# A change to a kernel

A Trainium2 kernel in raw Bass. Each change is traced through the code before it is run; then its result is given, and at the end why.

## The inputs

From the reference program:

~~~python
D_MODEL = 1024
BATCH = 1
SEQ = 256
DEPTH = 2
DEC_BATCH = 8
DEC_SEQ = 1
PAST_LEN = 1024
PAGE_SIZE = 128
BRANCH_W = D_MODEL // 2
HEAD_DIM = 64
ROPE_THETA = 500000.0
EPS = 1e-6
NEG = -1e30
FORCE = 1e9
Q_BLOCK = 128
HG_HEADS = 4
HG_K = BRANCH_W // HG_HEADS
HG_V = BRANCH_W // HG_HEADS
HG_CHUNK = 64
DSA_HEADS = BRANCH_W // HEAD_DIM
DSA_KV_HEADS = 2
IDX_HEADS = 8
IDX_DIM = 64
DSA_TOPK = 256
NSA_HEADS = BRANCH_W // HEAD_DIM
NSA_KV_HEADS = 2
CMP_BLOCK = 32
CMP_STRIDE = 16
CMP_HIDDEN = HEAD_DIM
SEL_BLOCK = 64
SEL_TOPN = 16
WINDOW = 512
DSA_KV_W = DSA_KV_HEADS * HEAD_DIM
NSA_KV_W = NSA_KV_HEADS * HEAD_DIM
IN_SPLITS = (
    HG_HEADS * HG_K, HG_HEADS * HG_K, HG_HEADS * HG_V, BRANCH_W,
    DSA_HEADS * HEAD_DIM, DSA_KV_W, DSA_KV_W, IDX_HEADS * IDX_DIM, IDX_DIM, IDX_HEADS, BRANCH_W,
    NSA_HEADS * HEAD_DIM, NSA_KV_W, NSA_KV_W, NSA_KV_W, NSA_KV_W, NSA_KV_W, NSA_KV_W, NSA_HEADS * 3, BRANCH_W,
    D_MODEL, D_MODEL, D_MODEL,
)
def setup_inputs(seed: int = 0) -> dict:
    key = jax.random.key(seed)
    ks = jax.random.split(key, 20)
    nrm = lambda k, shape, scale: scale * jax.random.normal(k, shape, jnp.float32)
    n_pages = PAST_LEN // PAGE_SIZE
    n_used = DEC_BATCH * n_pages
    n_phys = n_used + (n_used + 3) // 4
    page_table = jax.random.permutation(ks[2], n_phys)[:n_used].reshape(DEC_BATCH, n_pages).astype(jnp.int32)
    wc = min(WINDOW, PAST_LEN)
    return {
        'x_prompt': nrm(ks[0], (BATCH, SEQ, D_MODEL), 1.0),
        'x_sample': nrm(ks[1], (DEC_BATCH, DEC_SEQ, D_MODEL), 1.0),
        'cache_kv': nrm(ks[3], (DEPTH, n_phys, PAGE_SIZE, CACHE_W), 1.0),
        'page_table': page_table,
        'state_win': nrm(ks[4], (DEPTH, DEC_BATCH, wc, WIN_W), 1.0),
        'state_hgrn': nrm(ks[5], (DEPTH, DEC_BATCH, HG_HEADS, HG_K, HG_V), 0.3),
        'norm_g': 1.0 + nrm(ks[6], (DEPTH, D_MODEL), 0.02),
        'w_in': nrm(ks[7], (DEPTH, D_MODEL, IN_COLS), D_MODEL ** -0.5),
        'hgrn_lb_logits': nrm(ks[8], (DEPTH, HG_HEADS * HG_K), 0.5),
        'hgrn_onorm_g': 1.0 + nrm(ks[9], (DEPTH, HG_HEADS * HG_V), 0.02),
        'dsa_qk_norm_g': 1.0 + nrm(ks[10], (DEPTH, 2, HEAD_DIM), 0.02),
        'dsa_idx_k_norm_g': 1.0 + nrm(ks[11], (DEPTH, IDX_DIM), 0.02),
        'nsa_qk_norm_g': 1.0 + nrm(ks[12], (DEPTH, 4, HEAD_DIM), 0.02),
        'nsa_cmp_pe': nrm(ks[13], (DEPTH, 2, CMP_BLOCK, HEAD_DIM), 0.1),
        'nsa_cmp_w1': nrm(ks[14], (DEPTH, 2, CMP_BLOCK * HEAD_DIM, CMP_HIDDEN), (CMP_BLOCK * HEAD_DIM) ** -0.5),
        'nsa_cmp_b1': nrm(ks[15], (DEPTH, 2, CMP_HIDDEN), 0.01),
        'nsa_cmp_w2': nrm(ks[16], (DEPTH, 2, CMP_HIDDEN, HEAD_DIM), CMP_HIDDEN ** -0.5),
        'w_branch': nrm(ks[17], (DEPTH, 3, BRANCH_W, D_MODEL), BRANCH_W ** -0.5),
        'w_out': nrm(ks[18], (DEPTH, D_MODEL, D_MODEL), D_MODEL ** -0.5),
    }
def setup_inputs(seed=0):
    import zlib
    import numpy as np
    out = dict(_drawn_inputs(seed))
    spreads = {}
    factors = {'hgrn_onorm_g': 5.776,
     'dsa_qk_norm_g': 7.088,
     'dsa_idx_k_norm_g': 6.094,
     'nsa_qk_norm_g': 4.405,
     'nsa_cmp_pe': 5.228,
     'nsa_cmp_b1': 43.758}
    for name, (base, spread) in spreads.items():
        noise = np.random.default_rng([zlib.crc32(name.encode()), seed]).standard_normal(out[name].shape)
        drawn = base * np.exp(spread * noise) if base else spread * noise
        out[name] = jnp.asarray(drawn.astype(out[name].dtype))
    for name, factor in factors.items():
        out[name] = (out[name] * factor).astype(out[name].dtype)
    return out
~~~

## The kernel

This version passes the check below. Parts that the changes do not touch are left out, as marked.

~~~python
import numpy as np
import concourse.bass as bass
from concourse import mybir
from contextlib import ExitStack
F32 = mybir.dt.float32
I32 = mybir.dt.int32
ALU = mybir.AluOpType
ACT = mybir.ActivationFunctionType
AXX = mybir.AxisListType.X
D = 1024
LP = 256
NS = 8
LT = LP + NS
DEPTH = 2
PAST = 1024
PAGE = 128
NPG = PAST // PAGE
BW = D // 2
HD = 64
NH = 8
KD = D // 128
TOPK_P, TOPK_S = 64, 256
CB, CS = 32, 16
NCP = (LP - CB) // CS + 1
NCS = (PAST - CB) // CS + 1
SB = 64
NSEL = PAST // SB + 1
WIN = 512
CW = 832
NEG, FORCE, TAKEN = -1e30, 1e9, -3e38
EPS = 1e-6
SCALE = HD ** -0.5
ROWS = NS * NH
NU = 5
NW = NS * NU
ST = CS // 2
NBLK = PAST // CS
NPB = LP // CS
C_HQ, C_HF, C_HI, C_HG = 0, 512, 1024, 1536
C_DQ, C_DK, C_IQ, C_IK, C_DG = 2048, 2560, 2816, 3328, 3400
C_NQ, C_NCK, C_NSK, C_NWK, C_NBG, C_NG, C_MA = 3912, 4424, 4680, 4936, 5192, 5216, 5728
Z_IQ, Z_DQ, Z_NQ, Z_IK, Z_DK, Z_NCK, Z_NSK, Z_NWK, Z_NCV, Z_IW, Z_NBG, Z_DV, Z_NSV, Z_HQ = (
    0, 4, 8, 12, 13, 14, 15, 16, 17, 18, 19, 20, 21, 24)
NZ = 28
def _pair(name, col, z, g, kind="T"):
    segs = [(col + 128 * g, 128), (col + 256 + 128 * g, 128)]
    return (name, segs, [(kind, z + 2 * g, 0, 128), (kind, z + 2 * g + 1, 128, 128)])
SLABS = [
# ... lines 49 to 67 left out
PAIRS = ("iq", "dq", "nq", "g1", "g2")
GROUPS = {"iq": (Z_IQ, 4, False, None), "k": (Z_IK, 5, True, [2, 1, 4, 5, 6]),
          "dq": (Z_DQ, 4, True, [0] * 4), "nq": (Z_NQ, 4, True, [3] * 4)}
FRONT = ["iq0", "iq1", "ikw", "rot iq", "dkv", "n1", "n2", "n3", "dq0", "ss k", "dq1", "rot k", "nq0", "ss dq", "nq1", "rot dq"]
SQUARES = {GROUPS[n][0] + i: (b, i, n) for n, b in (("k", 0), ("dq", 1), ("nq", 0)) for i in range(GROUPS[n][1])}
BACK = ["hf0", "hf1", "hq0", "hq1", "hi0", "hi1"]
GATES = ["g00", "g01", "g10", "g11", "g20", "g21"]
GATE_JOBS = [(n, j) for n in GATES for j in range(2)]
GATE_SLABS = [(f"m{_a}{i}", "mix", _a, i) for _a in range(3) for i in range(4)]
GATE_SLABS += [(f"b{_a}{i}", "branch", _a, i) for _a in range(3) for i in range(2)]
NMIX = 3 * KD
OUT_SLABS = [(f"o{i}", "out", 0, i) for i in range(4)]
SLAB_OF = {s[0]: s for s in SLABS}
STREAM = ([n for n in FRONT + BACK + GATES if n in SLAB_OF] + [s[0] for s in GATE_SLABS] + [s[0] for s in OUT_SLABS])
NSLOT = 3
def slab_dmas(name):
    if name in SLAB_OF:
        return len(SLAB_OF[name][1]) * (2 if name[:2] in PAIRS else 1)
    if name[0] == "b":
        return 1 if name[1] == "0" else 2
    return 1
SLOT_AT, SLOT_USES, SLOT_DMAS = {}, [0] * NSLOT, [0] * NSLOT
# ... lines 90 to 94 left out
JOB_AT, LAST_JOB, NJOB = {}, {}, 0
# ... lines 96 to 102 left out
LAST_USE = {}
# ... lines 104 to 106 left out
LAST_IN_SLOT = {SLOT_AT[_n][0]: _n for _n in STREAM}
CONST = {}
# ... lines 109 to 115 left out
NCONST = _off
NFIRST = 4 * 128
# ... lines 118 to 163 left out
def branch_gate_rows():
    m = np.zeros((24, 3, 4, 128), np.float32)
    for h in range(NH):
        for c in range(3):
            m[h * 3 + c, c, h % 4, (h // 4) * HD:(h // 4 + 1) * HD] = 1
    return m.reshape(24, 12 * 128)
def hybrid_step(nc, x_prompt, x_sample, cache_kv, page_table, state_win, state_hgrn, norm_g, w_in,
# ... lines 171 to 174 left out
    with ctx:
        def sb(name, shape, dt=F32):
            return ctx.enter_context(nc.sbuf_tensor(name, shape, dt))
        def sem(name):
            return ctx.enter_context(nc.semaphore(name))
# ... lines 180 to 186 left out
        Y = sb("Y", [128, 3, 4, LT])
        QF = sb("QF", [128, 3, 64])
        QC = sb("QC", [128, 2, NS * (ROWS + NH)])
# ... lines 190 to 193 left out
        NQ = PAST // 4
# ... lines 195 to 213 left out
        st = sb("st", [128, 64])
        spare = sb("spare", [128, 1])
        epsb = sb("epsb", [128, 1])
        sa = sb("sa", [128, 48])
        ARENA = 30680
        arena = sb("arena", [128, ARENA])
        def at(off, *shape, rows=128):
            n = int(np.prod(shape))
            assert off + n <= ARENA, (off, shape)
            v = arena[0:rows, off:off + n]
            if len(shape) == 2:
                v = v.rearrange("p (a b) -> p a b", a=shape[0])
            if len(shape) == 3:
                v = v.rearrange("p (a b c) -> p a b c", a=shape[0], b=shape[1])
            if len(shape) == 4:
                v = v.rearrange("p (a b c d) -> p a b c d", a=shape[0], b=shape[1], c=shape[2])
            return v
        Z = at(0, NZ, LT)
# ... lines 232 to 234 left out
        VD = at(18208, NS, 128)
        HSQ = at(26528, 4 * LT)
        HO = at(25472, 4, LT)
        HV = at(10656, 3, BW)
        RL = at(12192, 2, 384)
        acc = at(12960, 384)
        msk = at(13728, 384)
        QI = at(13344, 4 * 80)
        iwS = at(13664, NS)
        ikst = at(14112, 2, NPG, 2 * HD)
        RI = at(14112, PAST // 2)
# ... lines 246 to 249 left out
        SQ = (at(18208, 5, LT), at(22168, 4, LT))
        T1 = at(19528, 5, LT)
        T2 = at(20848, 5, LT)
        S = at(14112, NS, 4, 128)
        E_ = at(18208, 4, LP)
        D_ = at(19232, 4, LP)
        M_ = at(20256, 2, 1024)
# ... lines 257 to 259 left out
        AT = at(25472, 3, 4, 128)
        SX = (at(18208, 2, 512), at(19232, 2, 1024))
        PT = (at(21280, 2, 512), at(16128, 2, 1024))
        OC = at(22816, 3, 4, LP)
        SC = at(25888, 2, NH, NCP)
        XP = at(12192, 2, ST, 2 * NPB + 2)
# ... lines 266 to 270 left out
        PTC = at(10656, NH, LP)
        nbs = at(14112, LT)
        gsel = at(14376, 12, 128)
        V = at(0, NS, NPG, 2, 128)
        cT = at(8192, 2, 2, ST, 4 * NBLK)
        Vw = at(16384, NS, 4, 128)
        kst = at(18432, 4, 2, 512)
        kws = at(22528, 2, 4, 128)
        KT = at(23552, 2, 512)
        hbd = at(24576, 8, NCS)[0:HD]
        hsd = at(25080, 8, NCS)[0:HD]
        hid = at(25584, 2, 2, 2, NCS)[0:HD]
        ckd = at(26088, NS, NCS)
        CV = at(26592, NS, 128)
        so = at(27616, 3, 128)
        o3 = at(28000, 4, 4, NS)
        PTc = at(28128, ROWS)
        sc4 = at(28192, 64)
        dr = at(28256, 64)
        pn8 = at(28320, 3 * ROWS)[0:NS]
        PTcx = at(28512, NS * (ROWS + NH))[0:NCS]
        SS = at(20480, PAST + 8)
        SW = at(21512, WIN + 8)
        PTd = at(22032, 20, ROWS)
        PTx = (at(23312, 20, ROWS), at(24592, 20, ROWS))
        mix_at = [at(5280 + LT * d, LT) for d in range(KD)] + [at(27584 + LT * d, LT) for d in range(KD)]
        mix_at += [at(30408, LT)] + [at(29088 + LT * d, LT) for d in range(5)] + [at(9000 + LT * d, LT) for d in range(2)]
        raw = (at(5280, KD * LT), at(27584, KD * LT), at(29088, 6 * LT))
        sig = (at(0, KD * LT), at(KD * LT, KD * LT))
        sig_at = [at(LT * n, LT) for n in range(2 * KD)] + mix_at[2 * KD:]
        mT = at(6336, KD, LT)
        mtmp = at(8448, 2, LT)
        spill = nc.dram_tensor("spill", [2, 128, KD * LT], F32, kind="Internal").ap()
        xr = at(24000, 2, D)
        xsr = at(26048, D)[0:NS]
        SQX = at(18208, KD, LT)
        rstd = at(23500, LT)
        def K(name, rows=128):
            o, w = CONST[name]
            return cst[0:rows, o:o + w]
        ident, head_ones, ones, rot = K("ident"), K("head_ones"), K("ones"), K("rot")
        lvl = K("levels").rearrange("p (l t) -> p l t", l=8).bitcast(I32)
        causal = K("causal")
        ps = ctx.enter_context(nc.psum_tensor("ps", [128, 8, 512], F32))
        all_steps = []
        class Steps:
            def __init__(self, name, steps, lead=0):
                self.sem, self.steps, self.done, self.lead = sem(name), list(steps), 0, lead
                self.n = len(self.steps)
                all_steps.append(self)
            def __call__(self, r, step):
                return r * self.n + (self.steps.index(step) + 1 + self.lead * self.n)
            def before(self, r, step):
                assert self.lead
                return r * self.n + (self.steps.index(step) + 1)
            def mark(self, step):
                assert self.steps[self.done % len(self.steps)] == step, (step, self.steps, self.done)
                self.done += 1
                return 1
        consts_in, x_in, pages_in, small_in = sem("consts_in"), sem("x_in"), sem("pages_in"), sem("small_in")
        w1_in = sem("w1_in")
        S_in, gsel_in, v_in = sem("S_in"), sem("gsel_in"), [sem(f"v_in{i}") for i in range(2)]
        slab_in = [sem(f"slab_in{i}") for i in range(NSLOT)]
        ik_in = [[sem(f"ik_in{u}{i}") for i in range(2)] for u in range(2)]
        page_in = [[sem(f"page_in{i}{e}") for e in range(2)] for i in range(4)]
        win_in, rows_out, hg_out, hs_out, y_out, win_out = ([sem(f"win_in{i}") for i in range(2)], sem("rows_out"), sem("hg_out"), sem("hs_out"), sem("y_out"),
                                                    sem("win_out"))
        init_done, windows = sem("init_done"), sem("windows")
        x_ready = sem("x_ready")
        first_in, lb_in = sem("first_in"), sem("lb_in")
        nx_p = Steps("nx_p", [f"xT {k}" for k in range(KD)])
        nx_v = Steps("nx_v", [f"x {k}" for k in range(KD)])
        lb_v, lb_a = sem("lb_v"), sem("lb_a")
        proj_ready, proj_free = sem("proj_ready"), sem("proj_free")
        norm_a = Steps("norm_a", [f"sq {k}" for k in range(KD)] + ["rstd"])
        norm_v = Steps("norm_v", ["small"] + [f"hT {k}" for k in range(KD)])
        norm_p = Steps("norm_p", ["small", "sum"])
        y_p = Steps("y_p", [f"y {k}" for k in range(KD)] + ["ys"])
        y_a = Steps("y_a", ["y 0", "y 1"])
        y_v = Steps("y_v", ["y 0", "y 1", "ys"])
        grp_a = Steps("grp_a", ["sq k", "rs k", "sq dq", "rs dq", "sq nq", "rs nq"])
        grp_p = Steps("grp_p", ["rot iq", "ss k", "rot k", "ss dq", "rot dq", "ss nq", "rot nq"])
        grp_v = Steps("grp_v", ["zr iq", "zn k", "zr k", "zn dq", "zr dq", "zn nq", "zr nq"])
        rows_p = Steps("rows_p", ["rows"])
        rows_a = Steps("rows_a", ["rows"])
        pidx_p = Steps("pidx_p", ["iw"] + [f"dot {h}" for h in range(NH)])
        pidx_a = Steps("pidx_a", ["iw"] + [f"relu {h}" for h in range(NH)])
        pidx_v = Steps("pidx_v", [f"acc {h}" for h in range(NH)] + ["mask"])
        sidx_v = Steps("sidx_v", ["qf", "iwd", "iws", "new", "flat", "left out"])
        sidx_p = Steps("sidx_p", ["iwb", "flat"])
        sidx_a = Steps("sidx_a", ["new", "relu"])
        skey_p = Steps("skey_p", ["T 0", "dot 0", "T 1", "T 2", "dot 1", "dot 2", "T 3", "dot 3"], lead=1)
        skey_a = Steps("skey_a", [f"T {u}" for u in range(4)])
        LV = list(range(9))
        hg_a = Steps("hg_a", ["gates", "ln"] + [f"e {i}" for i in LV] + ["far", "o", "kfT", "kd", "sfin", "od", "odT", "sq", "ln ss", "rs"])
        hg_v = Steps("hg_v", ["f", "d 0"] + sum([[f"d {i + 1}"] * (i < 8) + [f"m {i}"]
                     + ([f"a {i - 1}"] if i else ["a diag"]) * (i <= 7) for i in LV], []) + ["fq", "vd", "dqk", "sn 0", "sn 1"])
        hg_p = Steps("hg_p", ["a diag"] + [f"a {i}" for i in range(8)] + ["o", "kfT", "kd", "sfin", "qk", "od", "kv 0", "odT", "kv 1", "ss"])
        GH = [(t, g) for t in range(2) for g in range(2)]
        mx_p = Steps("mx_p", [f"m {n}" for n in range(NMIX)])
        mx_a = Steps("mx_a", [f"m {n}" for n in range(NMIX)])
# ... lines 372 to 386 left out
        GR = list(range(NS // 2))
# ... lines 388 to 401 left out
        HEADS = (0, 4, 1, 5, 2, 6, 3, 7)
# ... lines 403 to 407 left out
        def values(a, t):
            return (row[:, t, 128:256], row[:, t, 704:832], wrow[:, t, 128:256])[a]
        def slab_view(name):
            slot = SLOT_AT[name][0]
            k = 4 if name[0] == "b" else KD
            return slab[:, slot, :].rearrange("p (k c) -> p k c", k=k)
# ... lines 414 to 440 left out
        def blocks_of(s, k, u):
            return cT[halves[u], s // 2 % 2, :, :, :].rearrange("p v t (g b n) -> p v g b n t", g=2, b=2)[:, :, :, s % 2, 16 * k:16 * k + 16, :]
        def pairs_of(bank, g, u):
            return ps[halves[g], bank, :].rearrange("p (v n t u) -> p v n t u", v=2, t=ST, u=2)[:, :, :, :, u]
        def key_and_selected(pg, c):
            return bass.AP(pg.tensor, pg[:, c:c + 128].offset, [pg.ap[0], [576, 2], [1, 128]], runtime_checks=pg.runtime_checks)
        def page_numbers(engine, odd):
            return {(s, i): engine.value_load(pt[0:1, s * NPG + i:s * NPG + i + 1], min_val=0, max_val=cache_kv.shape[1] - 1)
                    for s in range(NS) for i in range(odd, NPG, 2)}
        def page_rows(l, page):
            return cache_kv[bass.ds(l, 1), bass.ds(page, 1), :, :].rearrange("a b p c -> p (a b) c")[:, 0]
        def load_index_keys(engine, l, pair, pages):
            u = pair % 2
            engine.wait_ge(skey_p.sem, skey_p(l, f"T {pair - 2}") if pair >= 2 else skey_p.before(l, f"T {pair + 2}"))
            for i in range(NPG):
                for h in range(2):
                    if (2 * pair + h, i) in pages:
                        engine.dma_start(ikst[:, u, i, h * HD:h * HD + HD], page_rows(l, pages[2 * pair + h, i])[:, 256:320])\
                            .then_inc(ik_in[u][i % 2], 16)
        def load_keys(engine, l, s, odd, pages):
            for k in range(4):
                u = s * 4 + k
                pg = page_rows(l, pages[s, 2 * k + odd])
                if s:
                    engine.wait_ge(pg_p.sem, pg_p(l, f"T {(s - 1) * NU + k}"))
                engine.dma_start(kst[:, u % 4, odd, 0:128], pg[:, 0:128]).then_inc(page_in[u % 4][odd], 16)
                engine.dma_start(kst[:, u % 4, odd, 128:512], pg[:, 320:704]).then_inc(page_in[u % 4][odd], 16)
        def load_values(engine, l, s, odd, pages):
            for k in range(4):
                pg = page_rows(l, pages[s, 2 * k + odd])
                engine.dma_start(V[:, s, 2 * k + odd, :, :], key_and_selected(pg, 128)).then_inc(v_in[odd], 16)
        def first_keys(engine, l, odd, pages):
            engine.wait_ge(at_p.sem, at_p(l, "o 21"))
            load_keys(engine, l, 0, odd, pages)
            load_values(engine, l, 0, odd, pages)
        def window_values(engine, l, s):
            sw = state_win[l, s].rearrange("(t p) c -> p t c", t=4)
            engine.dma_start(Vw[:, s, :, :], sw[:, :, 128:256]).then_inc(v_in[1], 16)
        @block.sync
        def _(sp):
# ... lines 481 to 484 left out
            def small_loads(l):
                l1 = bass.ds(l, 1)
                sp.dma_start(norm_row, norm_g[l1, :].rearrange("a (k p) -> (a k) p", k=KD)).then_inc(small_in, 16)
                sp.dma_start(gho[:, :], hgrn_onorm_g[l1, :].rearrange("a (h v) -> v (a h)", h=4)).then_inc(small_in, 16)
                sp.dma_start(gains_row[0:2, :], dsa_qk_norm_g[l1].rearrange("a g d -> (a g) d")).then_inc(small_in, 16)
                sp.dma_start(gains_row[2:3, :], dsa_idx_k_norm_g[l1]).then_inc(small_in, 16)
                sp.dma_start(gains_row[3:7, :], nsa_qk_norm_g[l1].rearrange("a g d -> (a g) d")).then_inc(small_in, 16)
                sp.dma_start(pe_row, nsa_cmp_pe[l1].rearrange("a k s d -> s (a k) d")).then_inc(small_in, 16)
                sp.dma_start(b1[0:HD, :], nsa_cmp_b1[l1].rearrange("a k d -> d (a k)")).then_inc(small_in, 16)
                for i, (kv, c) in enumerate(((0, 0), (0, HD), (1, 0))):
                    sp.dma_start(w2[:, i, c:c + HD], nsa_cmp_w2[l, kv]).then_inc(small_in, 16)
            sp.wait_ge(init_done, 2)
            small_loads(0)
            for l in range(DEPTH):
# ... lines 499 to 588 left out
        def _(pool):
# ... lines 590 to 593 left out
            nc.gpsimd.memset(HVs, 0.0)
            pool.drain().then_inc(init_done, 1)
            pool.wait_ge(pages_in, 16)
            pages = page_numbers(pool, 1)
# ... lines 598 to 625 left out
                    pool.wait_ge(mx_a.sem, mx_a(l, f"m {8 * a + 7}"))
                    if l:
                        pool.wait_ge(back_in[a], l * 16)
                    pool.dma_start(spill[a], raw[a]).then_inc(spill_out[a], 16)
                    if a == 0:
                        first_keys(pool, l, 1, pages)
                        window_values(pool, l, 0)
                pool.wait_ge(cp_v.sem, cp_v(l, "prompt done"))
                pool.wait_ge(rows_out, l * 96 + 96)
                for s in range(NS):
                    if s:
                        load_keys(pool, l, s, 1, pages)
                    if s == 2:
                        pool.wait_ge(spill_out[0], l * 16 + 16)
                    if s in (2, 4, 6):
                        load_values(pool, l, s // 2, 1, pages)
                        window_values(pool, l, s // 2)
                pool.wait_ge(dc_p.sem, dc_p(l, "h 3"))
                for s in range(4, NS):
                    load_values(pool, l, s, 1, pages)
                    window_values(pool, l, s)
            pool.wait_ge(rows_out, DEPTH * 96)
            pool.wait_ge(win_out, DEPTH * 16)
            pool.wait_ge(hg_out, DEPTH * 16)
            pool.wait_ge(hs_out, DEPTH * 16)
        def is_T(job):
            return job[0] not in "VS"
        @block.tensor
        def _(pe):
            mm = nc.tensor.matmul
            pe.wait_ge(first_in, 16)
            pe.wait_ge(init_done, 2)
            def small_transposes(l):
                pe.wait_ge(small_in, l * 160 + 160)
                nc.tensor.transpose(ps[:, 7, 0:71], small_row[0:71, :], ident[0:71, 0:71]).then_inc(norm_p.sem, norm_p.mark("small"))
            def sum_squares(l, k):
                pe.wait_ge(norm_a.sem, norm_a(l, f"sq {k}"))
                last = mm(ps[:, 6, 0:LT], ones, SQX[:, k, :], start=(k == 0), stop=(k == KD - 1))
                if k == KD - 1:
                    last.then_inc(norm_p.sem, norm_p.mark("sum"))
            pe.wait_ge(x_in, 48)
            for k in range(KD):
                c = slice(k * 128, k * 128 + 128)
                for t in range(2):
                    nc.tensor.transpose(ps[:, k, t * 128:t * 128 + 128], xr[:, t, c], ident)
                nc.tensor.transpose(ps[:, k, LP:LT], xsr[:, c], ident[0:NS, 0:NS]).then_inc(nx_p.sem, nx_p.mark(f"xT {k}"))
            pe.wait_ge(nx_v.sem, nx_v(0, f"x {KD - 1}"))
            small_transposes(0)
            for k in range(KD):
                sum_squares(0, k)
            pe.sem_inc(skey_p.sem, skey_p.n)
            for l in range(DEPTH):
                def project(name, only=None):
                    slot, use, dmas = SLOT_AT[name]
                    v = slab_view(name)
                    pe.wait_ge(slab_in[slot], (l * SLOT_DMAS[slot] + dmas) * 16)
                    jobs = SLAB_OF[name][2]
                    for j, job in enumerate(jobs):
                        if only not in (None, j):
                            continue
                        n = JOB_AT[name, j]
                        pe.wait_ge(proj_free, l * NJOB + (n + 1))
                        if is_T(job):
                            for k in range(KD):
                                if n == 0:
                                    pe.wait_ge(norm_v.sem, norm_v(l, f"hT {k}"))
                                last = mm(ps[0:job[3], n % 2, 0:LT], v[:, k, job[2]:job[2] + job[3]], hT[:, k, :], start=(k == 0), stop=(k == KD - 1))
                            last.then_inc(proj_ready, 1)
                        elif job[0] == "S":
                            heads = [slab_view(f"hi{i // 2}")[:, :, 128 * (i % 2):128 * (i % 2) + 128] for i in range(4)]
                            for k in range(KD):
                                for i in range(4):
                                    last = mm(ps[eight[i], n % 2, 0:128], hT[:, k, seq_cols], heads[i][:, k, :], start=(k == 0), stop=(k == KD - 1))
                            last.then_inc(proj_ready, 1)
                        else:
                            o, width = job[2], job[3]
                            for t in range(2):
                                for k in range(KD):
                                    last = mm(ps[:, n % 2, t * 256:t * 256 + width], hT[:, k, t * 128:t * 128 + 128],
                                              v[:, k, o:o + width], start=(k == 0), stop=(k == KD - 1))
                            last.then_inc(proj_ready, 1)
                            if job[1] == "hv":
                                continue
                            pe.wait_ge(proj_free, l * NJOB + (n + 2))
                            for k in range(KD):
                                last = mm(ps[0:NS, (n + 1) % 2, 0:width], hT[:, k, seq_cols], v[:, k, o:o + width],
                                          start=(k == 0), stop=(k == KD - 1))
                            last.then_inc(proj_ready, 1)
                def group(step):
                    kind, name = step.split()
                    z, n, normed, _ = GROUPS[name]
                    if name == "iq" and l == 0:
                        pe.wait_ge(consts_in, 16)
                    if kind == "ss":
                        prev = {"k": "iq", "dq": "k", "nq": "dq"}[name]
                        pe.wait_ge(grp_a.sem, grp_a(l, f"sq {name}"))
# ... lines 722 to 765 left out
                def dots(n):
                    if n >= 2:
                        pe.wait_ge(pidx_a.sem, pidx_a(l, f"relu {n - 2}"))
                    h = HEADS[n]
                    r, j, bank = halves[h // 4], h % 4, 4 + n % 2
                    mm(ps[:, bank, 0:128], Z[r, Z_IQ + j, 0:128], Z[r, Z_IK, 0:128], start=True, stop=True)
                    mm(ps[:, bank, 128:384], Z[r, Z_IQ + j, 128:256], Z[r, Z_IK, 0:256], start=True, stop=True)\
                        .then_inc(pidx_p.sem, pidx_p.mark(f"dot {n}"))
                def key_transposes(pair):
                    u = pair % 2
                    for i in range(2):
                        pe.wait_ge(ik_in[u][i], (l * 2 + pair // 2 + 1) * NPG * 16)
                    if pair >= 2:
                        pe.wait_ge(skey_a.sem, skey_a(l, f"T {pair - 2}"))
                    for i in range(NPG):
                        last = nc.tensor.transpose(ps[:, 2 + 2 * u + i // 4, (i % 4) * 128:(i % 4) * 128 + 128], ikst[:, u, i, :], ident)
                    last.then_inc(skey_p.sem, skey_p.mark(f"T {pair}"))
                def key_scores(pair):
                    pe.wait_ge(skey_a.sem, skey_a(l, f"T {pair}"))
                    for i, h2 in enumerate(halves):
                        last = mm(ps[h2, 6, :], QI[:, pair * ROWS:(pair + 1) * ROWS], ikT[:, pair % 2, i * 512:i * 512 + 512],
                                  start=(pair == 0), stop=(pair == 3))
                    last.then_inc(skey_p.sem, skey_p.mark(f"dot {pair}"))
# ... lines 789 to 820 left out
                def arrived(name):
                    slot, use, dmas = SLOT_AT[name]
                    pe.wait_ge(slab_in[slot], (l * SLOT_DMAS[slot] + dmas) * 16)
                    return slab_view(name)
                def mix(bank, after=None):
                    n = next(mixes)
                    if after is not None:
                        pe.wait_ge(mx_a.sem, mx_a(l, f"m {after}"))
                    a, d = n // KD, n % KD
                    v = arrived(f"m{a}{d // 2}")
                    for k in range(KD):
                        last = mm(ps[:, bank, 0:LT], v[:, k, (d % 2) * 128:(d % 2) * 128 + 128], hT[:, k, :], start=(k == 0), stop=(k == KD - 1))
                    last.then_inc(mx_p.sem, mx_p.mark(f"m {n}"))
                def mixed(n):
                    pe.wait_ge(mx_a.sem, mx_a(l, f"m {n}"))
# ... lines 836 to 899 left out
                def outer(i):
                    for h in range(4):
                        last = mm(ps[:, (2, 3, 6, 7)[h], :], HK[eight[h], :], VD[eight[h], 4 * i:4 * i + 4, :], start=True, stop=True)
                    last.then_inc(hg_p.sem, hg_p.mark(f"kv {i}"))
# ... lines 904 to 914 left out
                def scores(a, t):
                    _, zq, zk = attn[a]
                    for j in range(4):
                        for g, r in enumerate(halves):
                            q = Z[r, zq + j, t * 128:t * 128 + 128]
                            if t == 0:
                                last = mm(ps[:, g, j * 128:j * 128 + 128], q, Z[r, zk, 0:128], start=True, stop=True)
                            else:
                                last = mm(ps[:, 2 + 2 * g + j // 2, (j % 2) * 256:(j % 2) * 256 + 256], q, Z[r, zk, 0:256], start=True, stop=True)
                    last.then_inc(at_p.sem, at_p.mark(f"s {a}{t}"))
# ... lines 925 to 1010 left out
                def page_scores(w):
                    s, j = w // NU, w % NU
                    pe.wait_ge(pg_a.sem, pg_a(l, f"K {w}"))
                    first, end = s == 0, s == NS - 1
                    if j < 4:
                        for a, h in enumerate(halves):
                            last = mm(ps[h, j // 2, (j % 2) * 256:(j % 2) * 256 + 256], QC[:, a, s * ROWS:(s + 1) * ROWS],
                                      KT[:, w % 2, a * 256:(a + 1) * 256], start=first and j % 2 == 0, stop=end and j % 2 == 1)
                    else:
                        last = mm(ps[0:ROWS, 2, :], QC[:, 1, s * ROWS:(s + 1) * ROWS], KT[:, w % 2, :], start=first, stop=end)
                    last.then_inc(pg_p.sem, pg_p.mark(f"s {w}"))
                def taken_from(w):
                    pe.wait_ge(pg_v.sem, pg_v(l, f"C {w}"))
                    pe.wait_ge(pg_a.sem, pg_a(l, f"C {w}"))
                def compress(g, part):
                    kv = part // 2
                    for t in range(4 * (part % 2), 4 * (part % 2) + 4):
                        last = mm(ps[:, 7, kv * 256:(kv + 1) * 256], w1[:, kv, t, :], cT[:, g % 2, kv, t, :], start=(t == 0), stop=(t == ST - 1))
                    if part == 3:
                        last.then_inc(dc_p.sem, dc_p.mark(f"h {g}"))
                def compressed(g):
                    pe.wait_ge(dc_a.sem, dc_a(l, f"hid {g}"))
                    for x in range(2):
                        mm(ps[:, 7, 0:2 * NCS], w2[:, x, :], hid[:, 0, x].rearrange("p b n -> p (b n)"), start=(x == 0), stop=(x == 1))
                    for b in range(2):
                        for x in range(2):
                            o = 128 + 128 * b + HD * x
                            last = mm(ps[0:NCS, 7, o:o + HD], hid[:, 1, x, b, :], w2[:, 2, 0:HD], start=True, stop=True)
                    last.then_inc(dc_p.sem, dc_p.mark(f"w {g}"))
                for w in range(NW):
# ... lines 1041 to 1045 left out
                    if j < 4:
                        for e in range(2):
                            pe.wait_ge(page_in[u % 4][e], (l * NS + s + 1) * 32)
                        if w >= 2:
                            taken_from(w - 2 if (w - 2) % NU < 4 else w - 4)
                        for bank, cols in ((kb, (0, 384)), (kb + 1, (128, 256))):
                            for a, c in enumerate(cols):
                                for i in range(2):
                                    o = a * 256 + i * 128
                                    last = nc.tensor.transpose(ps[:, bank, o:o + 128], kst[:, u % 4, i, c:c + 128], ident)
                    else:
                        pe.wait_ge(win_in[s % 2], (l * 4 + s // 2 + 1) * 16)
# ... lines 1058 to 1149 left out
                def rows_again(k):
                    pe.wait_ge(nx_v.sem, nx_v(l + 1, f"x {k}"))
                    c = slice((k % 4) * 128, (k % 4) * 128 + 128)
                    for t in range(2):
                        last = nc.tensor.transpose(ps[:, 4 + 2 * t + k // 4, c], xT[:, k, t * 128:t * 128 + 128], ident)
                    last.then_inc(y_p.sem, y_p.mark(f"y {k}"))
                for d in range(KD):
                    v = arrived(f"o{d // 2}")
                    if d >= 4:
                        pe.wait_ge(nx_v.sem, nx_v(l + 1, f"x {d - 4}"))
                    for k in range(KD):
                        last = mm(ps[:, d % 4, 0:LT], v[:, k, (d % 2) * 128:(d % 2) * 128 + 128], mT[:, k, :], start=(k == 0), stop=(k == KD - 1))
                    last.then_inc(ga_p.sem, ga_p.mark(f"o {d}"))
                    if ends and d >= 2:
                        rows_again(d - 2)
                    if not ends and d == 1:
                        small_transposes(l + 1)
                    if not ends and d >= 2:
                        sum_squares(l + 1, d - 2)
                for k in (KD - 2, KD - 1):
                    if ends:
                        rows_again(k)
                    else:
                        sum_squares(l + 1, k)
            for k in range(KD):
                last = nc.tensor.transpose(ps[0:NS, k // 4, (k % 4) * 128:(k % 4) * 128 + 128], xT[:, k, seq_cols], ident)
            last.then_inc(y_p.sem, y_p.mark("ys"))
        IW_SCALE = NH ** -0.5 * HD ** -0.5
        taken = float(np.float32(TAKEN))
        @block.scalar
        def _(act):
            A = nc.scalar.activation
            def copy(out, in_, scale=1.0):
                return A(out, in_, ACT.Copy, scale=scale)
            def silu_gates(a):
                y = Y[:, a].rearrange("p a j t -> p (a j t)")
                A(y, y, ACT.Silu)
            act.sem_inc(proj_free, 2)
            for l in range(DEPTH):
                for k in range(KD):
                    act.wait_ge(nx_v.sem, nx_v(l, f"x {k}"))
                    A(SQX[:, k, :], xT[:, k, :], ACT.Square).then_inc(norm_a.sem, norm_a.mark(f"sq {k}"))
                act.wait_ge(norm_p.sem, norm_p(l, "sum"))
                A(rstd, ps[:, 6, 0:LT], ACT.Ln, scale=1.0 / D, bias=epsb[:, :])
                act.drain()
                A(rstd, rstd, ACT.Exp, scale=-0.5).then_inc(norm_a.sem, norm_a.mark("rstd"))
                if l == 0:
                    act.wait_ge(lb_v, 1)
                    A(lbl[:, 0:DEPTH, :], lbl[:, 0:DEPTH, :], ACT.Exp).then_inc(lb_a, 1)
                def evacuate(name, only=None):
                    for j, job in enumerate(SLAB_OF[name][2]):
                        if only not in (None, j):
                            continue
                        n = JOB_AT[name, j]
                        act.wait_ge(proj_ready, l * NJOB + (n + 1))
                        src = ps[0:min(job[3], 128), n % 2, 0:LT]
                        if job[0] == "F":
                            A(fT[:, job[1], :], src, ACT.Sigmoid)
                            A(kT[:, job[1], :], src, ACT.Sigmoid, scale=-1.0).then_inc(proj_free, 1)
                            continue
                        if job[0] == "S":
                            for i in range(4):
                                last = copy(HVs[eight[i], :], ps[eight[i], n % 2, 0:128])
                            last.then_inc(proj_free, 1)
                            continue
                        if name == "ikw":
                            b, i, _ = SQUARES[Z_IK]
                            for h in halves:
                                copy(Z[h, Z_IK, :], ps[0:HD, n % 2, 0:LT])
                                A(SQ[b][h, i, :], ps[0:HD, n % 2, 0:LT], ACT.Square)
# ... lines 1220 to 1241 left out
                def roots(name):
                    n = GROUPS[name][1]
                    act.wait_ge(grp_p.sem, grp_p(l, f"ss {name}"))
                    A(T1[:, 0:n, :], ps[:, 2:2 + n, 0:LT], ACT.Ln, bias=epsb[:, :])
                    act.drain()
                    A(T1[:, 0:n, :], T1[:, 0:n, :], ACT.Exp, scale=-0.5).then_inc(grp_a.sem, grp_a.mark(f"rs {name}"))
# ... lines 1248 to 1271 left out
                def relus(n):
                    act.wait_ge(pidx_p.sem, pidx_p(l, f"dot {n}"))
                    if n >= 2:
                        act.wait_ge(pidx_v.sem, pidx_v(l, f"acc {n - 2}"))
                    A(RL[:, n % 2, :], ps[:, 4 + n % 2, 0:384], ACT.Relu).then_inc(pidx_a.sem, pidx_a.mark(f"relu {n}"))
                def take_keys(pair):
                    act.wait_ge(skey_p.sem, skey_p(l, f"T {pair}"))
                    if pair >= 2:
                        act.wait_ge(skey_p.sem, skey_p(l, f"dot {pair - 2}"))
                    copy(ikT[:, pair % 2, :].rearrange("p (b c) -> p b c", b=2), ps[:, 2 + 2 * (pair % 2):4 + 2 * (pair % 2), :])\
                        .then_inc(skey_a.sem, skey_a.mark(f"T {pair}"))
# ... lines 1283 to 1294 left out
                act.wait_ge(hg_v.sem, hg_v(l, "f"))
                A(D_, fT[:, :, 0:LP], ACT.Ln).then_inc(hg_a.sem, hg_a.mark("ln"))
                evacuate("hi0")
                take_keys(3)
                DE = (E_, D_)
# ... lines 1300 to 1306 left out
                mixes = iter(range(NMIX))
                def take(bank, func=ACT.Copy):
                    n = next(mixes)
                    act.wait_ge(mx_p.sem, mx_p(l, f"m {n}"))
                    A(mix_at[n], ps[:, bank, 0:LT], func).then_inc(mx_a.sem, mx_a.mark(f"m {n}"))
                for i in range(1, 9):
                    act.wait_ge(hg_v.sem, hg_v(l, f"d {i}"))
# ... lines 1314 to 1341 left out
                hsq = HSQ.rearrange("p (i c) -> p i c", i=3)
                A(hsq[:, 0:2, :], ps[:, 4:6, 0:352], ACT.Ln, scale=1.0 / 128, bias=epsb[:, :])
                A(hsq[:, 2, :], ps[:, 1, 0:352], ACT.Ln, scale=1.0 / 128, bias=epsb[:, :]).then_inc(hg_a.sem, hg_a.mark("ln ss"))
                act.drain()
                A(HSQ, HSQ, ACT.Exp, scale=-0.5).then_inc(hg_a.sem, hg_a.mark("rs"))
                def exps(a):
                    for t, g in GH:
                        act.wait_ge(at_v.sem, at_v(l, f"s {a}{t}{g}"))
                        x = SX[t][:, g, :].rearrange("p (j s) -> p j s", j=4)
                        c = 8 * t + 4 * g
                        for j in range(4):
                            A(x[:, j, :], x[:, j, :], ACT.Exp, bias=st[:, c + j:c + j + 1], accum_out=sa[:, c + j:c + j + 1])
                        act.drain().then_inc(at_a.sem, at_a.mark(f"e {a}{t}{g}"))
                        if a == 0 and (t, g) != (0, 0):
                            take((6, 7, 6)[2 * t + g - 1])
                        if a and t:
                            take((6, 0)[g])
# ... lines 1359 to 1395 left out
                A(nbs[0:24, :], Z[32:56, Z_IW, :], ACT.Exp, scale=-1.0).then_inc(cp_a.sem, cp_a.mark("nb"))
                for bank in (7, 5, 6, 7):
                    take(bank)
                def shift(g):
                    act.wait_ge(dc_p.sem, dc_p(l, f"h {g}"))
                    copy(hbd, ps[HD:128, 7, :].rearrange("p (x n) -> p x n", x=8)[:, :, 1:]).then_inc(dc_a.sem, dc_a.mark(f"hb {g}"))
                def hidden(g):
                    act.wait_ge(dc_v.sem, dc_v(l, f"sum {g}"))
                    for kv in range(2):
                        last = A(hid[:, kv].rearrange("p g b n -> p (g b) n"), hsd[:, 4 * kv:4 * kv + 4, :], ACT.Silu, bias=hbias[0:HD, kv:kv + 1])
                    last.then_inc(dc_a.sem, dc_a.mark(f"hid {g}"))
                def take_compressed(g):
                    act.wait_ge(dc_p.sem, dc_p(l, f"w {g}"))
                    copy(ckd[:, 2 * g:2 * g + 2, :].rearrange("p b n -> p (b n)"), ps[:, 7, 0:2 * NCS])
                    copy(CV[0:NCS, 2 * g:2 * g + 2, :].rearrange("p b n -> p (b n)"), ps[0:NCS, 7, 128:384]).then_inc(dc_a.sem, dc_a.mark(f"c {g}"))
# ... lines 1411 to 1446 left out
                A(SW[0:ROWS, 0:WIN + 1], SW[0:ROWS, 0:WIN + 1], ACT.Exp, bias=st[0:ROWS, 44:45], accum_out=sa[0:ROWS, 44:45])
                A(SS[:, 0:PAST + 1], SS[:, 0:PAST + 1], ACT.Exp, bias=st[:, 43:44], accum_out=sa[:, 43:44])
                act.drain().then_inc(dc_a.sem, dc_a.mark("e"))
                take(5)
                act.wait_ge(dc_p.sem, dc_p(l, "PT"))
                for i in range(2):
                    copy(PTd[:, 8 * i:8 * i + 8, :].rearrange("p i r -> p (i r)"), ps[:, 2 + 4 * i, :])
                copy(PTd[:, 16:20, :].rearrange("p i r -> p (i r)"), ps[:, 4, 0:256])
                copy(pn8, ps[0:NS, 4, 256:448])
                act.drain().then_inc(dc_a.sem, dc_a.mark("PT"))
                take(3)
                act.drain()
                for a in range(3):
                    if a < 2:
                        act.wait_ge(back_in[a], l * 16 + 16)
                        x = sig[a]
                    else:
                        x = raw[2]
                    A(x, x, ACT.Sigmoid).then_inc(ga_a.sem, ga_a.mark(f"sg {a}"))
                take(3, ACT.Sigmoid)
                take(5, ACT.Sigmoid)
            for t in range(2):
                act.wait_ge(y_p.sem, y_p(0, f"y {4 * t + 3}"))
                copy(xr[:, 0, t * 512:t * 512 + 512], ps[:, 4 + t, :]).then_inc(y_a.sem, y_a.mark(f"y {t}"))
        @block.vector
        def _(ve):
            TT, TS, STT, TC = nc.vector.tensor_tensor, nc.vector.tensor_scalar, nc.vector.scalar_tensor_tensor, nc.vector.tensor_copy
            RED = nc.vector.tensor_reduce
            def rest():
                ve.memset(spare[:, :], 0.0)
            ve.memset(epsb[:, :], EPS)
            ve.memset(lbl[:, DEPTH, :], 0.0)
            ve.memset(lb[:, :], 0.0)
            ve.memset(lb1[:, :], 1.0)
            ve.memset(sa[:, :], 0.0)
            ve.memset(tkv[:, :], 0.0)
            for q, h in enumerate(quarter):
                ve.memset(sgn[h, :], -1.0 if q in (1, 2) else 1.0)
            ve.drain().then_inc(init_done, 1)
            for k in range(KD):
                ve.wait_ge(nx_p.sem, nx_p(0, f"xT {k}"))
                TC(xT[:, k, :], ps[:, k, 0:LT]).then_inc(nx_v.sem, nx_v.mark(f"x {k}"))
            def small(l):
                ve.wait_ge(norm_p.sem, norm_p(l, "small"))
                TC(gx[:, :], ps[:, 7, 32:32 + KD])
                for h in halves:
                    TC(gains[h, :], ps[0:HD, 7, 64:71])
                    for a, r in enumerate(halves):
                        TC(peT[h, a, :], ps[r, 7, 0:CB])
                ve.drain().then_inc(norm_v.sem, norm_v.mark("small"))
            def lower_bounds():
                ve.wait_ge(lb_in, 32)
                ve.wait_ge(consts_in, 16)
                RED(st[:, 0:4], lbl[:, 0:DEPTH, :].rearrange("p l h -> p h l"), AXX, ALU.max)
                ve.drain()
                TT(lbl[:, 0:DEPTH, :], lbl[:, 0:DEPTH, :], st[:, 0:4].unsqueeze(1).to_broadcast([128, DEPTH, 4]), ALU.subtract).then_inc(lb_v, 1)
                ve.wait_ge(lb_a, 1)
                RED(st[:, 0:4], lbl[:, 0:DEPTH, :].rearrange("p l h -> p h l"), AXX, ALU.add)
                ve.drain()
                nc.vector.reciprocal(st[:, 4:8], st[:, 0:4])
                ve.drain()
# ... lines 1508 to 1510 left out
            for l in range(DEPTH):
# ... lines 1512 to 1563 left out
                def top_keys(c):
                    for _ in range(TOPK_P // 8):
                        nc.vector.max(top8[:, :], acc[:, c])
                        ve.drain()
                        nc.vector.match_replace(acc[:, c], top8[:, :], acc[:, c], taken)
                        ve.drain()
# ... lines 1570 to 1593 left out
                DE = (E_, D_)
                q, k = Z[:, Z_HQ:Z_HQ + 4, 0:LP], kT[:, :, 0:LP]
                tot = cb.rearrange("p h (c t) -> p h c t", c=4)[:, :, :, 63]
                def decays(i):
# ... lines 1598 to 1608 left out
                    else:
                        b = cb.rearrange("p h (c t) -> p h c t", c=4)
                        o = d.rearrange("p h (c t) -> p h c t", c=4)
                        T = lambda c: tot[:, :, c:c + 1].to_broadcast([128, 4, 64])
# ... lines 1613 to 1628 left out
                def merge(i, banks, level):
                    ve.wait_ge(hg_p.sem, hg_p(l, "a diag" if i < 0 else f"a {i}"))
                    rest()
                    for t in range(2):
                        nc.vector.copy_predicated(AT[:, t, :, :], lvl[:, level:level + 1, :].to_broadcast([128, 4, 128]),
                                                  ps[:, banks + t, :].rearrange("p (h t) -> p h t", h=4))
                    ve.drain().then_inc(hg_v.sem, hg_v.mark("a diag" if i < 0 else f"a {i}"))
                def left_out(rounds):
                    for n in rounds:
                        x = unsorted if n else scores_in
                        nc.vector.max(sorted_[all4, 8 * n:8 * n + 8], x[all4])
                        ve.drain()
                        if n < TOPK_S // 8 - 1:
                            nc.vector.match_replace(unsorted[all4], sorted_[all4, 8 * n:8 * n + 8], x[all4], taken)
                            ve.drain()
                def best_of_pairs():
                    for a in (0, 2):
                        TC(pairs_[eight[a]], sorted_[eight[a + 1]])
                    ve.drain()
                    for a, best in ((0, ALU.max), (2, ALU.min)):
                        STT(sorted_[eight[a]], pairs_[eight[a]], -1.0, sorted_[eight[a]], ALU.mult, best)
                    ve.drain()
                def sort_pairs():
                    r, x, o = slice(0, 64 + NS), sorted_, pairs_
                    d = NQ // 2
                    while d:
                        xs, os = (v[r].rearrange("p (n z d) -> p n z d", z=2, d=d) for v in (x, o))
                        TT(os[:, :, 0, :], xs[:, :, 0, :], xs[:, :, 1, :], ALU.max)
                        TT(os[:, :, 1, :], xs[:, :, 0, :], xs[:, :, 1, :], ALU.min)
                        ve.drain()
                        x, o, d = o, x, d // 2
# ... lines 1660 to 1672 left out
                def compared():
                    TS(dropped[all4], scores_in[all4], sgn[all4], tkv[all4, 0:1], ALU.mult, ALU.is_lt)
                    TS(equal[all4], scores_in[all4], sgn[all4], tkv[all4, 0:1], ALU.mult, ALU.is_equal)
                    ve.drain()
                    RED(tkv[all4, 2:3], dropped[all4], AXX, ALU.add)
                    RED(tkv[all4, 3:4], equal[all4], AXX, ALU.add)
                    ve.drain()
# ... lines 1680 to 1694 left out
                def dropped_ties():
                    nc.vector.tensor_tensor_scan(rank[all4], ones[all4, 0:1].to_broadcast([96 + NS, NQ + 1]), equal[all4], 0.0, ALU.mult, ALU.add)
                    ve.drain()
                    STT(equal[all4], rank[all4], tkv[all4, 1:2], equal[all4], ALU.is_gt, ALU.mult)
                    ve.drain()
                    TT(dropped[all4], dropped[all4], equal[all4], ALU.add)
                    ve.drain().then_inc(sidx_v.sem, sidx_v.mark("left out"))
# ... lines 1702 to 1756 left out
                def out_of_psum(a, t):
                    ve.wait_ge(at_p.sem, at_p(l, f"o {a}{t}"))
                    o, c = ps[:, 6 + t, :].rearrange("p (j t) -> p j t", j=4), slice(t * 128, t * 128 + 128)
                    last = TT(Y[:, 1, :, c], o, Y[:, 1, :, c], ALU.mult) if a == 0 else TC(OC[:, a, :, c], o)
                    last.then_inc(at_v.sem, at_v.mark(f"ev {a}{t}"))
                def normalised(a):
                    for t, g in GH:
                        ve.wait_ge(at_a.sem, at_a(l, f"e {a}{t}{g}"))
                        c, n = 8 * t + 4 * g, 128 * (t + 1)
                        x = SX[t][:, g, :].rearrange("p (j s) -> p j s", j=4)
                        nc.vector.reciprocal(st[:, 16 + c:20 + c], sa[:, c:c + 4])
                        ve.drain()
                        TT(x, x, st[:, 16 + c:20 + c].unsqueeze(2).to_broadcast([128, 4, n]), ALU.mult)
                        ve.drain().then_inc(at_v.sem, at_v.mark(f"n {a}{t}{g}"))
# ... lines 1771 to 1838 left out
                def join(g):
                    ve.wait_ge(dc_a.sem, dc_a(l, f"hb {g}"))
                    TT(hsd, ps[0:HD, 7, :].rearrange("p (x n) -> p x n", x=8)[:, :, 0:NCS], hbd, ALU.add).then_inc(dc_v.sem, dc_v.mark(f"sum {g}"))
# ... lines 1842 to 1980 left out
_INS = ['x_prompt', 'x_sample', 'cache_kv', 'page_table', 'state_win', 'state_hgrn', 'norm_g', 'w_in',
        'hgrn_lb_logits', 'hgrn_onorm_g', 'dsa_qk_norm_g', 'dsa_idx_k_norm_g', 'nsa_qk_norm_g', 'nsa_cmp_pe',
        'nsa_cmp_w1', 'nsa_cmp_b1', 'nsa_cmp_w2', 'w_branch', 'w_out']
_OUTS = [(1, LP, D), (NS, 1, D), (DEPTH, 1, LP, CW), (DEPTH, 1, LP, 256), (DEPTH, 1, 4, 128, 128),
         (DEPTH, NS, 1, CW), (DEPTH, NS, WIN, 256), (DEPTH, NS, 4, 128, 128)]
def kernel(**inputs):
# ... lines 1987 to 1995 left out
    for name, a in given.items():
        arrays[f"in_{name}_dram"] = a
        args.append(nc.dram_tensor(f"in_{name}_dram", a.shape, _mybir.dt.from_np(a.dtype), kind="ExternalInput").ap())
    for i, shape in enumerate(_OUTS):
        args.append(nc.dram_tensor(f"out_{i}_dram", shape, _mybir.dt.float32, kind="ExternalOutput").ap())
# ... lines 2001 to 2004 left out
~~~

## The check

Each version is built for the chip and then run in the instruction-level simulator with its race detector on. The run must end, and the outputs must be finite and agree with the reference within bounds. A version can fail by a data race, a semaphore race, a deadlock, NaN or inf, wrong values, a read of memory that it has not written, or a refusal by the build. The simulator fills memory that was never written with NaN and refuses most reads of bytes that still belong to an earlier tile.

## Change 1, to the kernel above

~~~diff
--- before.py
+++ after.py
@@ -301,6 +301,7 @@
         mT = at(6336, KD, LT)
         mtmp = at(8448, 2, LT)
         spill = nc.dram_tensor("spill", [2, 128, KD * LT], F32, kind="Internal").ap()
+        idle = at(30400, LT)
         xr = at(24000, 2, D)
         xsr = at(26048, D)[0:NS]
         SQX = at(18208, KD, LT)
@@ -338,6 +339,7 @@
         init_done, windows = sem("init_done"), sem("windows")
         x_ready = sem("x_ready")
         first_in, lb_in = sem("first_in"), sem("lb_in")
+        idle_set = sem("idle_set")
         nx_p = Steps("nx_p", [f"xT {k}" for k in range(KD)])
         nx_v = Steps("nx_v", [f"x {k}" for k in range(KD)])
         lb_v, lb_a = sem("lb_v"), sem("lb_a")
@@ -653,6 +655,11 @@
         @block.tensor
         def _(pe):
             mm = nc.tensor.matmul
+            def keep_busy(bank, n):
+                for _ in range(n):
+                    mm(ps[:, bank, 0:LT], idle[:, 0:128], idle, start=True, stop=True)
+            pe.wait_ge(idle_set, 1)
+            keep_busy(5, 9)
             pe.wait_ge(first_in, 16)
             pe.wait_ge(init_done, 2)
             def small_transposes(l):
@@ -688,6 +695,8 @@
                         if is_T(job):
                             for k in range(KD):
                                 if n == 0:
+                                    if k == 0:
+                                        keep_busy(5, 7)
                                     pe.wait_ge(norm_v.sem, norm_v(l, f"hT {k}"))
                                 last = mm(ps[0:job[3], n % 2, 0:LT], v[:, k, job[2]:job[2] + job[3]], hT[:, k, :], start=(k == 0), stop=(k == KD - 1))
                             last.then_inc(proj_ready, 1)
@@ -1185,7 +1194,9 @@
                 y = Y[:, a].rearrange("p a j t -> p (a j t)")
                 A(y, y, ACT.Silu)
             act.sem_inc(proj_free, 2)
+            act.wait_ge(init_done, 2)
             for l in range(DEPTH):
+                A(spare[:, :], epsb[:, :], ACT.Ln)
                 for k in range(KD):
                     act.wait_ge(nx_v.sem, nx_v(l, f"x {k}"))
                     A(SQX[:, k, :], xT[:, k, :], ACT.Square).then_inc(norm_a.sem, norm_a.mark(f"sq {k}"))
@@ -1474,6 +1485,8 @@
             RED = nc.vector.tensor_reduce
             def rest():
                 ve.memset(spare[:, :], 0.0)
+            ve.memset(idle, 0.0)
+            ve.drain().then_inc(idle_set, 1)
             ve.memset(epsb[:, :], EPS)
             ve.memset(lbl[:, DEPTH, :], 0.0)
             ve.memset(lb[:, :], 0.0)
~~~

### Trace

1. The hunks in order.
   - Hunk 1 names `idle = at(30400, LT)`, arena columns 30400 to 30664.
   - Hunk 2 adds the semaphore `idle_set`.
   - Hunk 3 defines `keep_busy(bank, n)` on the tensor queue. It waits `idle_set` at 1, then runs 9 matmuls into bank 5, columns 0:264.
   - Hunk 4 runs 7 more such matmuls in `project`, when n == 0 and k == 0, before the wait on `hT 0`.
   - Hunk 5 has the scalar queue wait `init_done` at 2, and each layer now opens with `A(spare, epsb, ACT.Ln)`.
   - Hunk 6 has the vector queue clear `idle` first, then drain and increment `idle_set`.

2. Bounds. 30400 + 264 = 30664, and ARENA is 30680, so the assert in `at` holds. The arena does not grow.

3. Who else owns those columns? `mix_at[16]` is `at(30408, LT)`, 30408 to 30672. `mix_at[21]` is 29088 + 4·264 = 30144 to 30408. `raw[2]` is 29088 to 30672. So `idle` shares 8 columns with mix 21 and 256 with mix 16. The other printed views end lower: `PTcx` at 29088, `raw[1]` at 29696, `xsr` at 27072. Some arena views are left out, and nothing is assumed of them.

4. First use in layer 0. The writer is `ve.memset(idle, 0.0)`, then `ve.drain().then_inc(idle_set, 1)`. The reader waits `pe.wait_ge(idle_set, 1)`. One increment and one waiter give value 1. The 7 matmuls in layer 0 read the same zeros later on the same queue. Can mix 16 overwrite them under the read? The scalar queue writes it in `take`, after `mx_p` for m 16, which a later matmul posts. The TensorE page of the Trainium skill states that matmuls start and complete in program order, so the earlier reads are over. Mix 21 is the same. The overlap is closed in layer 0.

5. Layer 1. There is no second memset, so the 7 matmuls read what layer 0 left. Is that written, finite and ordered? The last writer is `A(x, x, ACT.Sigmoid)` with x = `raw[2]`, over 30400 to 30664 entirely, marked `sg 2`. Values lie between 0 and 1, so no NaN arises. For order, the out projection on the tensor queue reads all `mT[:, k, :]` at d = 0, and `mT` is the gated sum, whose third branch needs those sigmoids. The tensor queue also waits `nx_v(1, "x 3")` at d = 7, and `sq 7` of layer 1 before `sum_squares(1, 7)`. That last mark comes from the scalar queue after its `sg 2` and after both last `take` calls. Scalar execution is strict FIFO, so the sigmoid is behind the wait. This closes on printed lines. The next write of the columns, mix 16 or 21 in layer 1, again follows a later matmul.

6. Bank 5 at the start. Nine matmuls write bank 5 with start=True. Then the transposes for k = 5 write bank 5 on the same queue, and the vector copy reads after `nx_p` x 5. No other engine touches PSUM before that. Closed.

7. Bank 5 before layer 0's `project`. The vector queue read it in `TC(xT[:, 5, :], ps[:, 5, 0:LT])`. The tensor queue waits `nx_v(0, "x 7")` before `small_transposes(0)`, so that read is done. Between them only bank 7 and bank 6 are written. Closed.

8. Bank 5 before layer 1's `project`. The last printed scalar reader is `take(5, ACT.Sigmoid)`, mix 23. As in step 5, the tensor queue waits `norm_a(1, "sq 7")`, posted by the scalar queue after it. The vector lines of the branch section are left out. Their products feed `mT`, and the vector's `x` updates of layer 1 come after them; `sq 7` itself waited `nx_v(1, "x 7")`. The out projection uses banks 0 to 3, `sum_squares` bank 6, `small_transposes` bank 7. So bank 5 is idle then.

9. Do the new has_written bits disturb a later group? The matmuls set bits on columns 0:264 of bank 5. Transposes and earlier matmuls already left bits there, and printed groups in bank 5, such as `dots`, open with start=True. `key_scores` and `page_scores`, which carry sums across calls, use banks 6 and 0 to 2. No sum is open in bank 5 at either place.

10. Operands. The stationary operand is [128,128], the moving one [128,264], both fp32 from partition 0. The output is 264 fp32 columns, 1056 bytes of a 2048-byte bank. Legal.

11. The scalar addition reads `epsb`. Its memset precedes the vector drain that gives one of two `init_done` increments, and the pool gives the other. Waiting for 2 needs both. Neither printed path to those increments waits on the scalar queue, so there is no cycle. Ln of 1e-6 is about -13.8, finite.

12. `spare` now has two writers. Vector `rest()` memsets it, and the scalar Ln writes it at each layer top. In layer 0 the Ln precedes `sq 0` on the scalar FIFO queue. The vector queue needs `rstd` before hT, and printed `rest()` calls sit in `merge`, which needs projected data. In layer 1, could the Ln meet a layer-0 `rest()`? The printed call in `merge` precedes marks `a diag` to `a 6`, then the attention marks; the scalar queue waits `at_v` s marks and `hidden`'s `dc_v` sum marks, all later on the vector queue. The following layer's `merge` again comes after `norm_a`. A `rest()` near the end of the layer, in left-out vector lines, would not be covered by an evident wait; no printed line shows one.

13. Weighing. No printed line leaves an access unordered. The riskiest access is the layer-1 read of `idle` over mix 16 and the sigmoid, closed by `pe.wait_ge(norm_a.sem, norm_a(l, f"sq {k}"))` in `sum_squares(l + 1, 7)`. The residual doubt is `spare` shared by two engines, where unseen `rest()` calls could make a data race. The forecast is a pass.

Verdict before the run: it passes the check (chance of passing: 80 in 100).

### Result

The version passed the check. It also gave the right result on a Trainium2 chip.

## Why change 1 passed

A near version failed with a data race:

~~~text
PsumBankConflict: PSUM bank conflict (core 0): PE WRITE(ps) and the earlier DVE READ(ps) both use PSUM bank 7, partitions 0-31, and nothing orders them: the earlier instruction is DVE instruction #25 and engine PE is only synchronized with DVE instructions through #19.
Prior Instruction I-10116 : DVE TensorCopy out=[dt.float32@peT_set+4096:[[64, 64], [1, 32]]] in=[dt.float32@ps_set+3584:[[4096, 64], [1, 32]]] 
[cut]
~~~

From that version to this one:

~~~diff
--- before.py
+++ after.py
@@ -660,5 +660,5 @@
                     mm(ps[:, bank, 0:LT], idle[:, 0:128], idle, start=True, stop=True)
             pe.wait_ge(idle_set, 1)
-            keep_busy(7, 9)
+            keep_busy(5, 9)
             pe.wait_ge(first_in, 16)
             pe.wait_ge(init_done, 2)
@@ -697,5 +697,5 @@
                                 if n == 0:
                                     if k == 0:
-                                        keep_busy(7, 7)
+                                        keep_busy(5, 7)
                                     pe.wait_ge(norm_v.sem, norm_v(l, f"hT {k}"))
                                 last = mm(ps[0:job[3], n % 2, 0:LT], v[:, k, job[2]:job[2] + job[3]], hT[:, k, :], start=(k == 0), stop=(k == KD - 1))
~~~

The change could most easily have broken at the bank of the idle matmuls. They discard their results, but each is still a PSUM write that needs every earlier reader of its bank ordered before it.

In layer 0, `keep_busy(5, 7)` runs before the `hT 0` wait. The vector engine last read bank 5 in `TC(xT[:, k, :], ps[:, k, 0:LT])` for k = 5. `pe.wait_ge(nx_v.sem, nx_v(0, f"x {KD - 1}"))` covers that read.

The near version used bank 7. After that wait, `small_transposes(0)` writes bank 7, and `small` reads it through `TC(peT[h, a, :], ps[r, 7, 0:CB])`. No printed wait on the tensor queue covers those copies before the 7 matmuls. Counting vector instructions without drains, and four `sgn` memsets, #19 is the `x 7` copy and #25 the `peT` copy to partition 64 from source partitions 0 to 63. This matches the message, and likely makes the pair `keep_busy(7, 7)` in layer 0.

The deciding rule, that two engines on one bank and quadrant must be ordered, is in the message and in the Trainium skill's PSUM page. In layer 1, `sum_squares` waits for `sq 7`, which itself follows `x 7`.

The trace in hindsight. The forecast was right. Step 7 decided it: bank 5's layer-0 read is covered by the wait on `x 7`. Step 6 says that no other engine touches PSUM before the copy of bank 5, which is too wide: the vector engine copies banks 0 to 4 before it, and the mark it waits for is `xT 5`. For bank 5 itself the conclusion holds. The overlaps in step 3 recount to 8 and 256 columns. Step 13 ranked the `idle` columns as riskiest, while the near version broke on the bank, which steps 6 to 8 had closed. Step 5's argument through `mT` and step 8's vector readers rest on left-out lines; the printed `sq 7` wait carries step 5 without `mT`. The pass settles step 12's doubt for the simulator: no race on `spare` was reported, whatever the unseen `rest()` calls are.

To carry over. When filler matmuls are added, list for the chosen PSUM bank the last reader on every other engine, and find the tensor-queue wait that covers that reader before the filler; a wait on an earlier copy by the same engine does not cover a later one.
